# A change to a kernel

A Trainium2 kernel in raw Bass. Each change is traced through the code before it is run; then its result is given, and at the end why.

## The inputs

From the reference program:

~~~python
D_MODEL = 1024
BATCH = 1
SEQ = 1024
DEPTH = 1
CHUNK = 64
BLOCK_Q = 128
N_BRANCH = 4
HEAD_DIM = 64
BRANCH_HEADS = 4
BRANCH_WIDTH = BRANCH_HEADS * HEAD_DIM
LRU_WIDTH = BRANCH_WIDTH
LRU_BLOCKS = BRANCH_HEADS
LRU_BLOCK = LRU_WIDTH // LRU_BLOCKS
LRU_C = 8.0
CONV_W = 4
SB_HEADS = BRANCH_HEADS
SB_WIDTH = BRANCH_WIDTH
GDN_HEADS = BRANCH_HEADS
GDN_WIDTH = BRANCH_WIDTH
RW_HEADS = BRANCH_HEADS
RW_WIDTH = BRANCH_WIDTH
W_LORA = 32
A_LORA = 32
G_LORA = 64
RW_LN_EPS = 64e-5
FFN_DIM = 2816
FFN_CONV_W = 3
EPS = 1e-6
LRU_IN = (LRU_WIDTH, LRU_WIDTH)
SB_IN = (SB_WIDTH, SB_WIDTH, SB_WIDTH)
GDN_IN = (GDN_WIDTH, GDN_WIDTH, GDN_WIDTH, GDN_WIDTH, GDN_HEADS, GDN_HEADS)
RW_IN = (RW_WIDTH, RW_WIDTH, RW_WIDTH, W_LORA, A_LORA, G_LORA)
MIXER_IN = (sum(LRU_IN), sum(SB_IN), sum(GDN_IN), sum(RW_IN))
IN_DIM = sum(MIXER_IN)
kernel_name = "hybrid_gated_parallel_mixer_trunk"
~~~

The reference program's inputs, by name, type and shape:

~~~text
x: float32 [1, 1024, 1024]
c: float32 [1, 1024]
norm1_g: float32 [1, 1024]
norm2_g: float32 [1, 1024]
final_g: float32 [1024]
w_ada: float32 [1, 1024, 6144]
b_ada: float32 [1, 6144]
w_in: float32 [1, 1024, 3208]
lru_conv_w: float32 [1, 4, 256]
lru_conv_b: float32 [1, 256]
lru_w_r: float32 [1, 4, 64, 64]
lru_b_r: float32 [1, 256]
lru_w_i: float32 [1, 4, 64, 64]
lru_b_i: float32 [1, 256]
lru_lambda: float32 [1, 256]
gdn_conv_w: float32 [1, 4, 768]
gdn_a_log: float32 [1, 4]
gdn_dt_bias: float32 [1, 4]
gdn_norm_g: float32 [1, 64]
rw_mu: float32 [1, 896]
rw_w0: float32 [1, 256]
rw_w_up: float32 [1, 32, 256]
rw_a0: float32 [1, 256]
rw_a_up: float32 [1, 32, 256]
rw_g_up: float32 [1, 64, 256]
rw_k_k: float32 [1, 256]
rw_k_a: float32 [1, 256]
rw_r_k: float32 [1, 4, 64]
rw_ln_g: float32 [1, 256]
rw_ln_b: float32 [1, 256]
w_branch: float32 [1, 4, 256, 1024]
w_gate: float32 [1, 4, 1024, 1024]
b_gate: float32 [1, 4, 1024]
w_out: float32 [1, 1024, 1024]
ffn_w_gate: float32 [1, 1024, 2816]
ffn_w_up: float32 [1, 1024, 2816]
ffn_conv_w: float32 [1, 3, 2816]
ffn_w_down: float32 [1, 2816, 1024]
~~~

## The kernel

This version passes the check below. Parts that the changes do not touch are left out, as marked.

~~~python
from contextlib import ExitStack
import numpy as np
import concourse.bass as bass
from concourse import mybir
F32 = mybir.dt.float32
F32R = mybir.dt.float32r
ALU = mybir.AluOpType
ACT = mybir.ActivationFunctionType
P = 128
D = 1024
S = 1024
KT = D // P
HALF = 512
NB = S // P
# ... lines 15 to 59 left out
            UNIT[_unit] = U_MIX + len(U_KIND)
            U_KIND.append(_unit)
        _at += 24 if _kind == "raw" else 30
        JOBS[_i].append((_kind, _k, UNIT[_unit], _at))
    _q = _end
assert _q == 4 * NB and U_MIX + len(U_KIND) == U_BR
# ... lines 66 to 76 stand in the diff
_INV_T = ["rw_Ym", "gd_Ym", "rw_T", "gd_T", "rw_TT", "gd_TT"]
_SUM = ["rw_s", "gd_s", "rw_Yd", "gd_Yd"]
# ... lines 79 to 87 stand in the diff
               + _INV_T * 2 + _INV_T[:2] + ["+rw_kkr", "+rw_gs", "+rw_gs"] + _INV_T[2:] + _INV_T
               + ["rw_Ym", "gd_Ym", "+rw_gm", "+rw_k2", "rw_TT", "gd_TT"]
               + ["new_u", "+rw_bonp"] + ["rw_S"] * 4 + ["gd_S"] * 4
               + ["+rw_ar", "+rw_ar", "+rw_km", "new_u", "+rw_bm", "+rw_tl", "+rw_tl"] + ["rw_S"] * 4 + ["gd_S"] * 4
               + ["gd_oz", "+gd_kn", "+gd_kq", "+gd_dtm"]),
# ... lines 93 to 120 left out
M = {n: i for i, n in enumerate(MASKS)}
CHUNK_MASKS = ["tri", "strict", "nstrict", "neg", "lv1", "lv1T", "lv2", "lv4", "lv8", "lv16", "lv32", "ident"]
CM = {n: len(MASKS) * P + i * CHUNK for i, n in enumerate(CHUNK_MASKS)}
MSK_TILES = len(MASKS) + len(CHUNK_MASKS) * CHUNK // P
def mask_table():
    r = np.arange(P)[:, None]
    c = np.arange(P)[None, :]
    same = (r // CHUNK) == (c // CHUNK)
# ... lines 129 to 131 left out
    for s in (1, 2, 4, 8, 16, 32):
        t[f"lv{s}"] = (r // (2 * s) == c // (2 * s)) & (r % (2 * s) >= s) & (c % (2 * s) < s)
# ... lines 134 to 139 left out
def program(nc, a, out):
    ctx = ExitStack()
    with ctx:
        def sb(name, shape, dt=F32):
            return ctx.enter_context(nc.sbuf_tensor(name, shape, dt))
# ... lines 145 to 147 left out
        def sem(name):
            name = group_of.get(name, name)
            if name not in sems:
                sems[name] = ctx.enter_context(nc.semaphore(name))
            return sems[name]
        def done(label, i):
            group = group_of[label]
            assert (label, i) == ORDER[group][emitted[group]], (label, i, ORDER[group][emitted[group]])
            emitted[group] += 1
            return sem(label)
        def at(label, i, nth=None):
            places = [n for n, e in enumerate(ORDER[group_of[label]]) if e == (label, i)]
            return places[-1 if nth is None else nth - 1] + 1
# ... lines 161 to 172 left out
        state = sb("state", [P, 2, 2, P])
        tk = sb("tk", [P, 6, 32])
# ... lines 175 to 183 left out
        rw_dec = sb("rw_dec", [P, 2, 4])
# ... lines 185 to 200 left out
        mbank = ctx.enter_context(nc.psum_tensor("mbank", [P, 4, HALF], F32))
        gb = [gbank[:, i, :] for i in range(4)]
        mb = [mbank[:, i, :] for i in range(4)]
# ... lines 204 to 223 left out
        rw, gd = {}, {}
# ... lines 225 to 242 left out
        uw, u_all = room("uw", 512), room("u", 512)
# ... lines 244 to 268 left out
        SQ_F, ACC_F, RSTD_F = 9, 12, 13
# ... lines 270 to 304 left out
        def terms(prod, up, gate):
# ... lines 306 to 389 left out
                sp.wait_ge(sem("gated"), i * 4 + 4)
# ... lines 391 to 419 left out
            sp.wait_ge(sem("r3"), at("r3", NB - 1))
# ... lines 421 to 423 left out
                    sp.wait_ge(sem("gated"), 4 * NB)
# ... lines 425 to 471 left out
        def _(pool):
# ... lines 473 to 558 left out
            for hf in range(2):
                for m in range(1, 7 - hf):
                    acc = fa[:, ACC_F, hf * HALF:(hf + 1) * HALF]
# ... lines 562 to 567 left out
        def _(pe):
# ... lines 569 to 573 left out
                    pe.wait_ge(sem("sq"), k + 1)
# ... lines 575 to 707 left out
            def gates(i, upto):
                while at_mm[i] < upto:
                    kind, k, u, end = next(job for job in JOBS[i] if job[3] > at_mm[i])
                    n, hf = divmod(k, 2)
                    length = 24 if kind == "raw" else 30
                    q = at_mm[i] - (end - length)
                    if q == 0 and hf == 0:
                        pe.wait_ge(sem("w_split"), u + 1)
                    if q < 24:
                        if q == 0:
                            pe.wait_ge(sem(f"gb{2 * hf}_read"), u)
                        step = min(upto - at_mm[i], 24 - q)
                        mm = gemm(2 * hf, u % 2, hf, h_hi, h_lo, KT, q, q + step)
                        if q + step == 24:
                            mm.then_inc(sem(f"gb{2 * hf}_full"), 1)
                    else:
                        if q == 24 and i * 4 + k == 0:
                            for nm, c_ in (("lru_hi", 2), ("lru_lo", 2), ("sb_hi", 8), ("sb_lo", 8)):
                                pe.wait_ge(sem(nm), c_)
                        elif q == 24:
                            pe.wait_ge(sem("gated"), i * 4 + k)
                        step = min(upto - at_mm[i], 30 - q)
                        mm = gemm(1, u % 2, hf, ra[:, 4 * n:4 * n + 2], ra[:, 4 * n + 2:4 * n + 4], 2, q - 24,
                                  q - 24 + step, KT * P)
                        if q + step == 30:
                            mm.then_inc(sem("gb1_full"), 1)
                    at_mm[i] += step
# ... lines 735 to 773 left out
            pe.wait_ge(sem("tk_g"), 1)
# ... lines 775 to 777 left out
            def key_norm(i):
                pe.wait_ge(sem("rw_sq"), at("rw_sq", i))
                pe.matmul(gb[3][:, 0:256], m_("bd"), rw["rn"], start=True, stop=True).then_inc(done("rw_p2", i), 1)
            def gd_norm(i):
                pe.wait_ge(sem("gd_sq"), at("gd_sq", i))
                pe.wait_ge(sem("rw_ln"), at("rw_ln", i))
                pe.matmul(gb[3], m_("bd"), gd["sq"], start=True, stop=True).then_inc(done("gd_g1", i), 1)
            def gd_sums(i):
                pe.wait_ge(sem("gd_bb"), at("gd_bb", i))
# ... lines 787 to 791 left out
                last.then_inc(done("gd_g2", i), 1)
# ... lines 793 to 798 left out
            def output_sums(i):
                pe.wait_ge(sem("rw_y"), at("rw_y", i))
# ... lines 801 to 804 left out
            def output_squares(i):
                pe.wait_ge(sem("rw_y2"), at("rw_y2", i))
                pe.matmul(gb[3][:, 256:512], m_("bd"), rw["y2"], start=True, stop=True).then_inc(done("rw_m2", i), 1)
            for i in range(NB):
                ar_i = ars[i % 2]
                FILL_S1, FILL_INV, FILL_LAST, FILL_STATE = FILL_OF[i]
                chunks = (slice(0, 64), slice(64, 128))
                def heads(bank, lhs, rhs, signal=None, off=0, first=None):
                    for h in range(4):
                        hc = slice(h * 64, h * 64 + 64)
                        for c in chunks:
                            mm = pe.matmul(mb[bank][c, off + h * 64:off + h * 64 + 64], lhs[c, hc],
                                           m_("ident")[c, c] if rhs is None else rhs[c, hc],
                                           start=True if first is None else first and h == 0, stop=True,
                                           skip_group_check=first is not None)
# ... lines 820 to 856 left out
                pe.wait_ge(sem("rw_tokBK"), at("rw_tokBK", i))
                pe.wait_ge(sem("rw_tokVA"), at("rw_tokVA", i))
# ... lines 859 to 866 left out
                if i:
                    pe.wait_ge(sem("rw_yc"), at("rw_yc", i - 1))
                    pe.wait_ge(sem("gd_lno"), at("gd_lno", i - 1))
# ... lines 870 to 875 left out
                pe.wait_ge(sem("gd_eg"), at("gd_eg", i))
# ... lines 877 to 889 left out
                for t in range(2):
                    last = pe.transpose(mb[1][:, (2 + t) * P:(3 + t) * P], gd["acc"][:, (4 + t) * P:(5 + t) * P], m_("ident"))
# ... lines 892 to 894 left out
                gates(i, FILL_S1[2])
                pe.wait_ge(sem("rw_x"), at("rw_x", i))
                c0, c1 = chunks
                def inv_product(bank, lhs, rhs, h, src, dst, s_=None, upper=0):
                    hc = slice(h * 64, h * 64 + 64)
                    o_, r_ = bank[dst, hc], rhs[src, hc]
                    if s_:
                        o_, r_ = halves(o_, s_, upper), halves(r_, s_, upper)
                    return pe.matmul(o_, lhs[src, hc], r_, start=True, stop=True)
                for lv in range(5):
                    size = 2 << lv
                    wide = None if lv == 0 else size
                    pe.wait_ge(sem("gd_T"), at("gd_T", i, lv + 1))
# ... lines 908 to 912 left out
                    mm.then_inc(done("inv_Y", i), 1)
                    gates(i, FILL_INV[lv])
                    pe.wait_ge(sem("gd_Ym"), at("gd_Ym", i, lv + 1))
                    if lv:
                        pe.wait_ge(sem("gd_TT"), at("gd_TT", i, lv))
                    if lv < 4:
                        for h in range(4):
                            inv_product(gb[3], gd["TT"], gd["Y"], h, c0, c0, size)
                            inv_product(mb[1], rw["TT"], rw["Y"], h, c1, c0, size)
                            inv_product(mb[1], rw["TT"], rw["Y"], h, c0, c1, size)
                            mm = inv_product(gb[3], gd["TT"], gd["Y"], h, c1, c1, size)
                        mm.then_inc(done("inv_Z", i), 1)
                    for h in range(4):
                        for n_, b_ in enumerate((rw, gd)):
                            bank = mb[2][:, 256 * n_:256 * n_ + 256]
                            inv_product(bank, b_["Y"], b_["TT"], h, c0, c0, size, 1)
                            mm = inv_product(bank, b_["Y"], b_["TT"], h, c1, c1, size, 1)
                    mm.then_inc(done("inv_ZT", i), 1)
# ... lines 931 to 950 stand in the diff
                        pe.wait_ge(sem("gd_S"), at("gd_S", i, 4))
                    elif i:
                        pe.wait_ge(sem("gd_S"), at("gd_S", i - 1))
                    else:
# ... lines 955 to 969 stand in the diff
                            for e, r in enumerate((0, 64)):
# ... lines 971 to 976 stand in the diff
                    for nm, terms, s_bank in (("rw", ((rw["tokBK"][R, 0:256], rw["u"]), (rw["tokBK"][R, 256:512], rw["tokVA"])), mb[0]),
                                              ("gd", ((gd["kd"][R, :], gd["u"]),), mb[1])):
                        for t in range(2):
                            for n_, (key, val) in enumerate(terms):
                                for r in (0, 64):
                                    hc = slice(t * P + r, t * P + r + 64)
                                    last = pe.matmul(s_bank[r:r + 64, hc], key[:, hc], val[R, hc],
# ... lines 984 to 1015 stand in the diff
            def branch_product(t):
                m, br = divmod(t, 2)
                un, c = m // 2, m % 2 * 512 + br * 256
                hi, lo = (w_hi[:, un, :], w_lo[:, un, :]) if un < 2 else (h_hi[:, 4 + un, :], h_lo[:, 4 + un, :])
                if t % 4 == 0:
# ... lines 1021 to 1023 left out
                else:
                    pe.wait_ge(sem("gated"), 4 * NB + t - 1)
# ... lines 1026 to 1032 left out
            def first_out_tile(k):
                if k == 0:
                    pe.wait_ge(sem("w_split"), U_OUT + 1)
                    pe.wait_ge(sem("rw_rno"), at("rw_rno", NB - 1))
# ... lines 1037 to 1050 left out
            pe.wait_ge(sem("gated"), 6 * NB - 1)
# ... lines 1052 to 1056 left out
            pe.wait_ge(sem("gated"), 6 * NB)
# ... lines 1058 to 1085 left out
            def product(p_, bank, count, pos, opens, ready=None):
                hi, lo = ring(pos)
                pe.wait_ge(sem("s_lo"), count + 1)
                for j in range(4):
# ... lines 1090 to 1093 left out
                    for which, (w, r) in enumerate(((hi, r_hi), (hi, r_lo), (lo, r_hi))):
                        mm = pe.matmul(bank, w[:, c], r, start=opens and j == 0 and which == 0, stop=j == 3 and which == 2,
                                       skip_group_check=True)
                mm.then_inc(sem("prod"), 1)
            def std_part(t, hf, k):
                for up in range(2):
# ... lines 1100 to 1104 left out
                    for which, (w, r) in enumerate(((hi, h_hi), (hi, h_lo), (lo, h_hi))):
                        mm = pe.matmul(std_bank(t, up, hf), w[:, c], r[:, k, cols], start=k == 0 and which == 0, stop=k == KT - 1 and which == 2,
                                       skip_group_check=True)
# ... lines 1108 to 1233 left out
        def _(act):
# ... lines 1235 to 1247 left out
                act.activation(fa[:, 8 + 2 * (k % 2) if k else 9, :], fa[:, k, :], ACT.Square).then_inc(sem("sq"), 1)
# ... lines 1249 to 1284 left out
            def lru_out_hi(c):
                act.wait_ge(sem("lru_o"), c + 1)
                act.activation(ra[:, c, :], fa[:, 12, :], ACT.Copy).then_inc(sem("lru_hi"), 1)
# ... lines 1288 to 1298 left out
            act.activation(fa[:, 3, :], fa[:, 11, :], ACT.Copy).then_inc(sem("c_moved"), 1)
            act.wait_ge(sem("c_moved"), 1)
            def in_read(j):
# ... lines 1302 to 1309 left out
                act.activation(fa[:, e_slot(u), hf * HALF:(hf + 1) * HALF], gb[2 * hf], ACT.Copy).then_inc(
# ... lines 1311 to 1313 left out
            for i in range(4):
                act.wait_ge(sem("v_turned"), i + 1)
                act.activation(vtok[:, i * HALF:(i + 1) * HALF], mb[i], ACT.Copy).then_inc(sem("v_copied"), 1)
# ... lines 1317 to 1340 left out
            def sb_copy(n):
# ... lines 1342 to 1346 left out
                act.activation(fa[:, 14 + n % 2, 0:keys], mbank[:, 2:4, :].rearrange("p b s -> p (b s)")[:, 0:keys],
                               ACT.Copy).then_inc(sem("sb_turned_read"), 1)
            def sb_hi(n):
# ... lines 1350 to 1352 left out
                act.activation(ra[:, 4:6, b * P:(b + 1) * P], gb[bank][:, 0:256].rearrange("p (c s) -> p c s", c=2),
                               ACT.Copy).then_inc(sem("sb_hi"), 1)
            def lora_read(n):
# ... lines 1356 to 1362 left out
                else:
                    act.activation(dst, gb[2] if hf else mb[3], ACT.Copy).then_inc(sem("lora_read"), 1)
# ... lines 1365 to 1425 left out
            act.activation(tk[:, 1, :].rearrange("p (b h) -> p b h", h=4), abt[:].rearrange("p (b h) -> p b h", h=8)[:, :, 4:8],
                           ACT.Sigmoid).then_inc(sem("tk_act"), 1)
            act.preload_act_table_set("natural_log_exp_and_others")
            act.wait_ge(sem("softplus_abs"), 2)
            softplus_act(2, 32)
            act.activation(ea[:], par[:, PAR["alog"]], ACT.Exp).then_inc(sem("ea"), 1)
            gate_raw(1)
            act.wait_ge(sem("tk_sums"), 1)
# ... lines 1434 to 1442 stand in the diff
                act.wait_ge(sem("rw_gm"), at("rw_gm", i))
                act.activation(rw["ex0"], rw["gm"], ACT.Exp, scale=-E_HALF).then_inc(done("rw_ex", i), 1)
                act.wait_ge(sem("rw_ex"), at("rw_ex", i, 1))
# ... lines 1446 to 1457 stand in the diff
                act.activation(rw["rn"], rw["rn"], ACT.Exp, scale=-0.5).then_inc(done("rw_rn", i), 1)
            def prep_gd_root(i):
                act.wait_ge(sem("gd_g1"), at("gd_g1", i))
                act.activation(gd["rn"], gb[3], ACT.Ln, bias=eps[:, 0:1]).then_inc(done("gd_ln", i), 1)
                act.wait_ge(sem("gd_ln"), at("gd_ln", i))
                act.activation(gd["rn"], gd["rn"], ACT.Exp, scale=-0.5).then_inc(done("gd_rn", i), 1)
# ... lines 1464 to 1469 stand in the diff
            prep_gd_root(0)
            prep_gd_decay(0)
            gate_raw(3)
            def gd_out_root(i):
                act.wait_ge(sem("gd_m"), at("gd_m", i))
                act.activation(gd["rno"], mb[1][:, 256:512], ACT.Ln, bias=eps[:, 0:1], scale=1.0 / HEAD).then_inc(done("gd_lno", i), 1)
                act.wait_ge(sem("gd_lno"), at("gd_lno", i))
                act.activation(gd["rno"], gd["rno"], ACT.Exp, scale=-0.5).then_inc(done("gd_rno", i), 1)
            def rw_out_square(i):
                act.wait_ge(sem("rw_yc"), at("rw_yc", i))
                act.activation(rw["y2"], rw["yc"], ACT.Square).then_inc(done("rw_y2", i), 1)
            def rw_out_root(i):
                act.wait_ge(sem("rw_m2"), at("rw_m2", i))
                act.activation(rw["u"], gb[3][:, 256:512], ACT.Ln, bias=eps[:, 1:2], scale=1.0 / HEAD).then_inc(done("rw_lno", i), 1)
                act.wait_ge(sem("rw_lno"), at("rw_lno", i))
                act.activation(rw["u"], rw["u"], ACT.Exp, scale=-0.5).then_inc(done("rw_rno", i), 1)
            for i in range(NB):
                ahead = i < NB - 1
                late = LATE_MIX[i]
                f_state = FILL_OF[i][3]
                mixes = [n for n, job in enumerate(JOBS[i]) if job[0] == "mix"]
                raws = [(job[1], job[3]) for job in JOBS[i][mixes[-1] + 1:]]
                def raw_gates(lo, hi):
                    for q, end in raws:
                        if lo < end <= hi:
                            gate_raw(q)
                def gate_sig(job):
                    n, hf = divmod(job, 2)
                    act.wait_ge(sem(f"gb{2 * hf}_full"), UNIT[("mix", i, n)] + 1)
                    if i * 4 + job:
                        act.wait_ge(sem("gated"), i * 4 + job)
                    act.activation(sig, gb[2 * hf], ACT.Sigmoid, bias=pc("b_gate", 8 * n + i)).then_inc(sem(f"gb{2 * hf}_read"), 1)
                def last_o_hi(n, made, o_):
                    act.wait_ge(sem(made), at(made, NB - 1))
                    act.activation(ra[:, 4 * n:4 * n + 2, O_COLS:], t2(o_), ACT.Copy).then_inc(sem("o_hi"), 1)
                act.wait_ge(sem("rw_p5"), at("rw_p5", i))
                act.activation(rw["tokBK"], mb[2], ACT.Copy).then_inc(done("rw_tokBK", i), 1)
                act.wait_ge(sem("rw_p4"), at("rw_p4", i))
                act.activation(rw["tokVA"], mb[3], ACT.Copy).then_inc(done("rw_tokVA", i), 1)
# ... lines 1509 to 1514 left out
                act.activation(gd["eg"], gb[3][:, 0:256], ACT.Exp).then_inc(done("gd_eg", i), 1)
# ... lines 1516 to 1522 left out
                else:
                    gate_sig(0)
                act.wait_ge(sem("rw_r1"), at("rw_r1", i))
                act.activation(rw["x"], mb[3][:, 0:256], ACT.Copy).then_inc(done("rw_x", i), 1)
                for job in range(0 if late else 1, 4 if FULL[i] else 3):
# ... lines 1528 to 1535 stand in the diff
                if ahead:
                    prep_decay(i + 1)
                    prep_norms(i + 1)
                else:
                    act.wait_ge(sem("gb1_full"), 4 * NB)
# ... lines 1541 to 1564 stand in the diff
                gate = fa[:, GATE_TILE + t % 4, :]
                act.activation(gate, gate, ACT.Sigmoid).then_inc(sem("gate_set"), 1)
            for t in range(4):
                raw_gate(t)
            for k in range(KT):
                act.wait_ge(sem("mixed"), 2 * k + 2)
                act.activation(h_hi[:, k, :], fa[:, k, :], ACT.Copy).then_inc(sem("mixed_hi"), 1)
                for t in range(2 * k + 4, min(2 * k + 6, 16)):
                    raw_gate(t)
            def square(m):
# ... lines 1575 to 1577 left out
                act.activation(fa[:, SQ + m % 2 if m else ACC, :], fa[:, m, :], ACT.Square).then_inc(sem("sq"), 1)
            def last_square(m, hf):
# ... lines 1580 to 1582 left out
                act.activation(fa[:, SQ + m % 2, c], fa[:, m, c], ACT.Square).then_inc(sem("sq"), 1)
# ... lines 1584 to 1589 left out
            def slot_hi(count, pos, src, used, made=None, landed=None):
# ... lines 1591 to 1596 left out
                act.activation(ring(pos)[0], src, ACT.Copy).then_inc(sem("s_hi"), 1)
# ... lines 1598 to 1641 left out
            def std_gate(t, hf):
# ... lines 1643 to 1648 left out
                act.activation(std_g[t][:, c], bank, ACT.Copy).then_inc(sem("c12"), 1)
# ... lines 1650 to 1654 left out
            def std_act_hi(t, hf):
                c = slice(hf * HALF, (hf + 1) * HALF)
                act.wait_ge(sem("act_mul"), 2 * hf + t + 1)
                act.activation(ffn_a[:, t, c], std_c[t][:, c], ACT.Copy).then_inc(sem("act_hi"), 1)
            def c12(made, odd):
                act.wait_ge(sem("prod"), made)
                act.activation(G[:, UP], banks(odd)[0], ACT.Copy).then_inc(sem("c12"), 1)
            def c21(made, odd):
                act.wait_ge(sem("prod"), made)
                act.activation(U[:, LO], banks(odd)[1], ACT.Copy).then_inc(sem("c21"), 1)
            def r2(made, odd, into):
                act.wait_ge(sem("prod"), made)
                act.activation(into, banks(odd)[1], ACT.Copy).then_inc(sem("r2"), 1)
# ... lines 1668 to 1670 left out
            def act_hi(t, odd):
                act.wait_ge(sem("act_mul"), t + 3)
                act.activation(ffn_a[:, odd, :], C, ACT.Copy).then_inc(sem("act_hi"), 1)
# ... lines 1674 to 1836 left out
        def _(dve):
            for k in range(1, 4):
                dve.wait_ge(sem("sq"), k + 1)
# ... lines 1840 to 1881 left out
            def softplus(nth, y, n, out_ap):
                st = sp_t[:, :, 0:n]
# ... lines 1884 to 1941 left out
            for c in range(2):
                x_, u_ = fa[:, c, :], fa[:, 12, :]
# ... lines 1944 to 2042 left out
                                     ALU.mult).then_inc(sem("tk_g"), 1)
# ... lines 2044 to 2047 left out
            st = {"n": 0, "seen": 0}
# ... lines 2049 to 2077 left out
            def prep_bonus(i):
                dve.wait_ge(sem("rw_ex"), at("rw_ex", i, 3))
# ... lines 2080 to 2083 left out
            def prep_decayed(i):
                ar = ars[i % 2].rearrange("p (t w c) -> p t w c", t=2, w=2)
                dve.wait_ge(sem("rw_rn"), at("rw_rn", i))
# ... lines 2087 to 2100 left out
            def prep_gd(i):
                dve.wait_ge(sem("gd_rn"), at("gd_rn", i))
                dve.tensor_tensor(gd["kn"], gd["acc"][:, 256:512], gd["rn"][:, 256:512], ALU.mult).then_inc(done("gd_kn", i), 1)
                dve.scalar_tensor_tensor(kbq[:, :, 1, :], t2(gd["acc"][:, 0:256]), HEAD ** -0.5, t2(gd["rn"][:, 0:256]),
                                         ALU.mult, ALU.mult).then_inc(done("gd_kq", i), 1)
                dve.wait_ge(sem("gd_g2"), at("gd_g2", i))
# ... lines 2107 to 2118 left out
            def gd_output(i):
                dve.wait_ge(sem("gd_rno"), at("gd_rno", i))
                dve.wait_ge(sem("gd_oz"), at("gd_oz", i))
                dve.tensor_tensor(gd["o"], gd["o"], gd["rno"], ALU.mult).then_inc(done("gd_o", i), 1)
            def rw_output(i):
                dve.wait_ge(sem("rw_rno"), at("rw_rno", i))
# ... lines 2125 to 2139 left out
            for i in range(NB):
                ahead = i < NB - 1
                def gated(job):
                    n, hf = divmod(job, 2)
                    dve.wait_ge(sem(f"gb{2 * hf}_read"), UNIT[("mix", i, n)] + 1)
                    dve.wait_ge(sem("gb1_full"), i * 4 + job + 1)
                    m_half = mix[:, hf * HALF:(hf + 1) * HALF]
                    if n == 0:
                        if hf == 0 and i:
                            dve.wait_ge(sem("mix_stored"), 16 * i)
                        dve.tensor_tensor(m_half, sig, gb[1], ALU.mult).then_inc(sem("gated"), 1)
                    else:
                        k = did(dve.tensor_tensor(sig, sig, gb[1], ALU.mult))
                        after(k)
                        dve.tensor_tensor(m_half, m_half, sig, ALU.add).then_inc(sem("gated"), 1)
                def first_blocks(nm, b_, turned, signal, add):
                    T, TT = b_["T"], b_["TT"]
# ... lines 2157 to 2164 left out
                    k2 = did(dve.tensor_tensor(t64(TT), over4("ident"), t64(TT), ALU.add if nm == "rw" else ALU.subtract))
# ... lines 2166 to 2171 left out
                dve.tensor_tensor(eo(rw["rkt"]), both(0)[:, :, 1], eo_mask("tri"), ALU.mult).then_inc(done("rw_akt", i), 1)
# ... lines 2173 to 2176 left out
                dve.wait_ge(sem("gd_eg"), at("gd_eg", i))
                did(dve.tensor_tensor(t2(gd["qd"]), kbq[:, :, 1, :], t2(gd["eg"]), ALU.mult))
                dve.wait_ge(sem("rw_p7"), at("rw_p7", i))
                dve.tensor_tensor(eo(rw["ltr"]), mbank[:, 2:4, 256:384].rearrange("p b (t c) -> p b t c", t=2), eo_mask("nstrict"),
                                  ALU.mult).then_inc(done("rw_ltr", i), 1)
                dve.tensor_tensor(eo(rw["TT"]), both(2)[:, :, 0], eo_mask("lv1T"), ALU.mult).then_inc(done("rw_ltr", i), 1)
                dve.tensor_tensor(eo(rw["rbt"]), both(2)[:, :, 1], eo_mask("tri"), ALU.mult).then_inc(done("rw_ltr", i), 1)
# ... lines 2184 to 2188 left out
                dve.tensor_tensor(eo(gd["qkt"]), both(0, 256)[:, :, 1], eo(gd["dt"]), ALU.mult).then_inc(done("gd_qkt", i), 1)
                dve.wait_ge(sem("rw_ltr"), at("rw_ltr", i, 2))
                first_blocks("rw", rw, mbank[:, 0:2, 0:P].rearrange("p b (t c) -> p b t c", t=2), "rw_p8", ALU.add)
# ... lines 2192 to 2195 left out
                if i and not LATE_MIX[i]:
                    gated(0)
                dve.wait_ge(sem("gd_g4"), at("gd_g4", i))
                dve.tensor_tensor(h64(gd["vb"]), h64(mb[1][:, 256:512]), per_head(i, 1, 64), ALU.mult).then_inc(done("gd_tok", i), 1)
                dve.tensor_tensor(h64(gd["kbe"]), h64(mb[1][:, 0:256]), per_head(i, 4, 64), ALU.mult).then_inc(done("gd_tok", i), 1)
                dve.tensor_tensor(h64(gd["kd"]), h64(mb[1][:, 0:256]), per_head(i, 3, 64), ALU.mult).then_inc(sem("pblk_read"), 1)
                dve.wait_ge(sem("gd_qkt"), at("gd_qkt", i))
                first_blocks("gd", gd, t64(mb[2][:, 0:256]), "gd_g6", ALU.subtract)
                if i and LATE_MIX[i]:
                    gated(0)
                for lv in range(5):
                    size = 2 << lv
# ... lines 2208 to 2218 stand in the diff
                        if i == 0:
                            gated(1)
                        elif not LATE_MIX[i]:
                            gated(2)
                    if lv == 2 and ahead:
                        prep_keys(i + 1)
                    if lv == 4 and ahead:
                        prep_key_scale(i + 1)
                    if lv < 4:
                        dve.wait_ge(sem("inv_Z"), at("inv_Z", i, lv + 1))
                        for nm, b_, bank in (("rw", rw, mb[1]), ("gd", gd, gb[3])):
                            T = halves(b_["T"], size, 0)
                            dve.tensor_tensor(T, T, halves(bank[:, 0:256], size, 0), ALU.subtract).then_inc(done(f"{nm}_T", i), 1)
                    dve.wait_ge(sem("inv_ZT"), at("inv_ZT", i, lv + 1))
                    for nm, b_, off in (("rw", rw, 0), ("gd", gd, 256)):
                        TT = halves(b_["TT"], size, 1)
                        dve.tensor_tensor(TT, TT, halves(mb[2][:, off:off + 256], size, 1), ALU.subtract).then_inc(done(f"{nm}_TT", i), 1)
                def new_values(par_):
                    R = slice(64 * par_, 64 * par_ + 64)
                    dve.wait_ge(sem("ws"), at("ws", i, par_ + 1))
                    dve.tensor_copy(u_all[R, :].rearrange("p (q e c) -> p e q c", e=2, c=64),
                                    (mbank[R, 1:3, 256:512] if par_ else mbank[R, 2:0:-1, 256:512]).rearrange("p e (q c) -> p e q c", c=64)).then_inc(done("new_u", i), 1)
                def next_state(par_):
                    for nm, st_, s_bank in (("rw", 0, mb[0]), ("gd", 1, mb[1])):
                        dve.wait_ge(sem(f"{nm}_s"), at(f"{nm}_s", i, par_ + 1))
                        for t in range(2):
                            for r in (0, 64):
                                e_ = t * P + 64 * par_ + 63
                                decay = rw_dec[r:r + 64, i % 2, 2 * t + par_:2 * t + par_ + 1] if nm == "rw" else gd["eg"][r:r + 64, e_:e_ + 1]
                                dve.scalar_tensor_tensor(state[r:r + 64, st_, t, r:r + 64], state[r:r + 64, st_, t, r:r + 64],
# ... lines 2249 to 2254 left out
                if FULL[i]:
                    gated(3)
                elif LATE_MIX[i]:
                    gated(2)
                new_values(0)
                if ahead:
# ... lines 2261 to 2263 left out
                dve.wait_ge(sem("rw_dec"), at("rw_dec", i))
# ... lines 2265 to 2287 left out
            def gate_times_branch(t):
                dve.wait_ge(sem("gate_set"), t + 1)
                dve.wait_ge(sem("br_full"), t + 1)
                dve.tensor_tensor(fa[:, GATE_TILE + t % 4, :], fa[:, GATE_TILE + t % 4, :],
                                  gbank[:, 2 * (t % 2):2 * (t % 2) + 2, :].rearrange("p b s -> p (b s)"), ALU.mult).then_inc(sem("gated"), 1)
            def add_to_mix(t):
# ... lines 2294 to 2296 left out
                dve.wait_ge(sem("gated"), 4 * NB + t + 1)
# ... lines 2298 to 2308 left out
            def add_squares(m):
                dve.wait_ge(sem("sq"), KT + m + 1)
# ... lines 2311 to 2318 left out
            def slot_sum(k, tmp, pair, landed, tmp_free=None):
                x_, y_, op = pair
# ... lines 2321 to 2324 left out
                dve.tensor_tensor(tmp, x_, y_, op).then_inc(sem("s_sum"), 1)
# ... lines 2326 to 2331 left out
            def add_last_squares(m, hf):
                c = slice(hf * HALF, (hf + 1) * HALF)
                nth = half_pos(m, hf) - 13
                dve.wait_ge(sem("sq"), KT + 7 + nth)
# ... lines 2336 to 2379 left out
            def std_conv2(t, hf):
                C_, G_ = std_c[t], std_g[t]
                dve.wait_ge(sem("c12"), 4 * hf + 2 * t + 2)
                a_, b_ = (1, HALF) if hf == 0 else (HALF, S)
                dve.scalar_tensor_tensor(C_[:, a_:b_], G_[:, a_ - 1:b_ - 1], pc("ffn_cw", 3 * t + 1), C_[:, a_:b_], ALU.mult,
                                         ALU.add).then_inc(sem("conv_tap"), 1)
            def std_conv3(t, hf):
                C_, G_ = std_c[t], std_g[t]
                dve.wait_ge(sem("conv_tap"), 18 + 2 * hf + t + 1)
                a_, b_ = (2, HALF) if hf == 0 else (HALF, S)
# ... lines 2390 to 2539 left out
            def last_tile(t, made):
                cw = kept(1)
                def half_conv(hf, tap):
                    a_, b_ = (tap, HALF) if hf == 0 else (HALF, S)
# ... lines 2544 to 2696 left out
    lru, sbw, gdn, rw = w[:, :512], w[:, 512:1280], w[:, 1280:2312], w[:, 2312:]
# ... lines 2698 to 2743 left out
~~~

## The check

Each version is built for the chip and then run in the instruction-level simulator with its race detector on. The run must end, and the outputs must be finite and agree with the reference within bounds. A version can fail by a data race, a semaphore race, a deadlock, NaN or inf, wrong values, a read of memory that it has not written, or a refusal by the build. The simulator fills memory that was never written with NaN and refuses most reads of bytes that still belong to an earlier tile. The race detector takes semaphore waits and drains, with what follows from them, as order. Queue order serves between TensorE's matmuls and transposes, except in the row-tile case below; on another engine it does not order a compute instruction's write after an earlier compute instruction's read, whatever the distance. It also counts as data races, when nothing orders them, two engines on one PSUM bank and 32-partition quadrant, reads included; two matmuls from different row tiles of one tiling mode into one bank and quadrant; and two Pool instructions in which different Q7 cores both read or both write the same 16 partitions, the cores being counted from each operand's start partition. A wait on an engine's compute instruction covers its earlier compute instructions. Most reads of SBUF or PSUM bytes last written under another tensor's name are refused, padding included.

## Change 1, to the kernel above

~~~diff
--- before.py
+++ after.py
@@ -66,11 +66,11 @@
 FULL = [RAW_PER_BLOCK[_i] == 4 for _i in range(NB)]
 LATE_MIX = [JOBS[_i][0][0] == "raw" for _i in range(NB)]
 FILL_TAIL, FILL_PRE = (6, 12, 18, 24), (48, 64, 76, 92, 110)
-FILL = {False: ((20, 44, 62), (73, 83, 93, 103, 113), 124, (136, 146, 158, 170, 192)),
-        True: ((20, 44, 62), (74, 86, 96, 108, 118), 128, (138, 146, 156, 168, 192)),
-        "first": ((130, 152, 170), (182, 194, 208, 222, 236), 248, (258, 268, 282, 298, 336)),
-        "full": ((20, 44, 62), (74, 84, 96, 108, 120), 132, (144, 154, 168, 184, 216)),
-        "last": ((20, 44, 62), (74, 84, 96, 108, 118), 124, (134, 142, 154, 170, 184, 200, 216))}
+FILL = {False: ((24, 50, 72), (84, 94, 104, 116, 128), 140, (156, 192)),
+        True: ((24, 50, 72), (84, 94, 104, 116, 126), 138, (154, 192)),
+        "first": ((134, 158, 176), (188, 200, 214, 227, 242), 257, (280, 336)),
+        "full": ((24, 50, 72), (84, 94, 104, 116, 130), 144, (164, 216)),
+        "last": ((24, 50, 72), (84, 94, 104, 116, 128), 140, (156, 180, 200, 216))}
 FILL_OF = [FILL["first" if _i == 0 else "last" if _i == NB - 1 else "full" if FULL[_i] else LATE_MIX[_i]] for _i in range(NB)]
 E_HALF = float(np.exp(-0.5))
 _INV_P = ["inv_Y", "inv_Z", "inv_ZT"]
@@ -79,9 +79,9 @@
 EVENTS = {
     "products": (["-rw_m1", "-gd_m", "rw_p6", "rw_p5", "rw_p4", "gd_g3", "rw_p7", "rw_p8", "rw_p3", "gd_g5", "-rw_m2", "rw_r1", "gd_g4", "gd_g6"]
                  + _INV_P * 4 + ["inv_Y", "inv_ZT", "r3"]
-                 + ["ws"] + _SUM + ["+rw_p2", "ws", "+gd_g1"] + _SUM + ["+gd_g2"]),
-    "functions": (["rw_tokBK", "rw_tokVA", "-gd_lno", "-gd_rno", "-rw_y2", "gd_eg", "-rw_lno", "-rw_rno", "rw_x", "uw"]
-                  + ["+rw_sq", "+rw_ex", "+rw_ex", "+rw_ex", "+rw_dec", "+gd_sq", "+gd_bb", "+rw_ln", "+rw_rn"]
+                 + ["ws", "+rw_p2"] + _SUM + ["ws", "+gd_g1"] + _SUM + ["+gd_g2"]),
+    "functions": (["rw_tokBK", "rw_tokVA", "-gd_lno", "-gd_rno", "-rw_y2", "gd_eg", "-rw_lno", "-rw_rno", "rw_x"]
+                  + ["+rw_sq", "+gd_sq", "+gd_bb", "uw", "uw", "+rw_ex", "+rw_ex", "+rw_ex", "+rw_dec", "+rw_ln", "+rw_rn"]
                   + ["+gd_ln", "+gd_rn", "rw_y", "gd_y2", "+gd_dt"]),
     "values": (["-rw_yc", "rw_akt", "rw_akt", "gd_kb", "-gd_o", "rw_ltr", "rw_ltr", "rw_ltr", "gd_ltr", "gd_qkt", "rw_T", "-rw_o", "rw_bon",
                 "gd_tok", "gd_tok", "gd_T"]
@@ -931,20 +931,20 @@
                 gates(i, FILL_LAST)
                 def u_bank(e, par_):
                     return mb[2 if e == par_ else 1]
-                for nm, off, b_, rhs, key in (("rw", 0, rw, rw["x"], rw["tokVA"][:, 256:512]), ("gd", 256, gd, gd["vb"], gd["kbe"])):
-                    pe.wait_ge(sem("gd_TT"), at("gd_TT", i, 5))
-                    for h in range(4):
-                        u_ = 256 + off // 2 + h // 2 * 64
-                        for c in chunks:
-                            pe.matmul(u_bank(h % 2, c.start // 64)[c, u_:u_ + 64], b_["TT"][c, h * 64:h * 64 + 64], rhs[c, h * 64:h * 64 + 64],
-                                      start=nm == "rw" and h < 2, stop=True, skip_group_check=True)
+                pe.wait_ge(sem("gd_TT"), at("gd_TT", i, 5))
+                for off, b_, key in ((0, rw, rw["tokVA"][:, 256:512]), (256, gd, gd["kbe"])):
                     for h in range(4):
                         r, o_ = 64 * (h % 2), off // 2 + h // 2 * 64
                         for c, bank in zip(chunks, (0, 3)):
                             last = pe.matmul(mb[bank][r:r + 64, o_:o_ + 64], key[c, h * 64:h * 64 + 64],
                                              b_["TT"][c, h * 64:h * 64 + 64], start=True, stop=True)
                 last.then_inc(done("r3", i), 1)
-                gates(i, FILL_STATE[0])
+                for nm, off, b_, rhs in (("rw", 0, rw, rw["x"]), ("gd", 256, gd, gd["vb"])):
+                    for h in range(4):
+                        u_ = 256 + off // 2 + h // 2 * 64
+                        for c in chunks:
+                            pe.matmul(u_bank(h % 2, c.start // 64)[c, u_:u_ + 64], b_["TT"][c, h * 64:h * 64 + 64], rhs[c, h * 64:h * 64 + 64],
+                                      start=nm == "rw" and h < 2, stop=True, skip_group_check=True)
                 def from_state(par_):
                     R = slice(64 * par_, 64 * par_ + 64)
                     if par_:
@@ -955,15 +955,6 @@
                         pe.wait_ge(sem("zero_set"), 5)
                     if par_ == 0:
                         pe.wait_ge(sem("uw"), at("uw", i))
-                    if par_:
-                        pe.wait_ge(sem("gd_Yd"), at("gd_Yd", i, 1))
-                    for nm, st, yb in (("gd", 1, 3), ("rw", 0, 2)):
-                        for t in range(2):
-                            y_ = slice(t * P + 64 * par_, t * P + 64 * par_ + 64)
-                            for r in (0, 64):
-                                q_ = ar_i[r:r + 64, t * 256 + P + 64 * par_:t * 256 + P + 64 * par_ + 64] if nm == "rw" else gd["qd"][r:r + 64, y_]
-                                pe.matmul(mb[yb][r:r + 64, y_], state[r:r + 64, st, t, r:r + 64], q_,
-                                          start=nm == "gd" and par_ == 0 and t == 0, stop=True, skip_group_check=True)
                     for st in range(2):
                         for t in range(2):
                             w_, u_ = par_ * 256 + st * P + t * 64, 256 + st * P + t * 64
@@ -971,6 +962,15 @@
                                 last = pe.matmul(u_bank(e, par_)[R, u_:u_ + 64], uw[r:r + 64, w_:w_ + 64], state[r:r + 64, st, t, r:r + 64],
                                                  start=False, stop=True, skip_group_check=True)
                     last.then_inc(done("ws", i), 1)
+                    if par_:
+                        pe.wait_ge(sem("gd_Yd"), at("gd_Yd", i, 1))
+                    for nm, st, y0 in (("gd", 1, 0), ("rw", 0, 256)):
+                        for t in range(2):
+                            y_ = slice(t * P + 64 * par_, t * P + 64 * par_ + 64)
+                            for r in (0, 64):
+                                q_ = ar_i[r:r + 64, t * 256 + P + 64 * par_:t * 256 + P + 64 * par_ + 64] if nm == "rw" else gd["qd"][r:r + 64, y_]
+                                pe.matmul(mb[3][r:r + 64, y0 + y_.start:y0 + y_.stop], state[r:r + 64, st, t, r:r + 64], q_,
+                                          start=nm == "gd" and par_ == 0 and t == 0, stop=True, skip_group_check=True)
                 def to_state(par_):
                     R = slice(64 * par_, 64 * par_ + 64)
                     pe.wait_ge(sem("new_u"), at("new_u", i, par_ + 1))
@@ -984,32 +984,30 @@
                                                      start=n_ == 0 and (nm == "rw" or par_ == 1), stop=n_ == len(terms) - 1,
                                                      skip_group_check=nm == "gd")
                         last.then_inc(done(f"{nm}_s", i), 1)
-                    for nm, terms, yb in (("rw", ((rw["u"], rw["rbt"]), (rw["tokVA"], rw["rkt"])), 2), ("gd", ((gd["u"], gd["qkt"]),), 3)):
+                    for nm, terms, y0 in (("rw", ((rw["u"], rw["rbt"]), (rw["tokVA"], rw["rkt"])), 256), ("gd", ((gd["u"], gd["qkt"]),), 0)):
                         for t in range(2):
                             for lhs, rhs in terms:
                                 for r in (0, 64):
                                     hc, c = slice(t * P + r, t * P + r + 64), t * P + 64 * par_
-                                    last = pe.matmul(mb[yb][r:r + 64, c:c + 64], lhs[R, hc], rhs[R, hc], start=False, stop=True,
+                                    last = pe.matmul(mb[3][r:r + 64, y0 + c:y0 + c + 64], lhs[R, hc], rhs[R, hc], start=False, stop=True,
                                                      skip_group_check=True)
                         last.then_inc(done(f"{nm}_Yd", i), 1)
                 from_state(0)
-                gates(i, FILL_STATE[1])
-                to_state(0)
                 if i < NB - 1:
                     key_norm(i + 1)
-                gates(i, FILL_STATE[2])
+                to_state(0)
+                gates(i, FILL_STATE[0])
                 from_state(1)
                 if i < NB - 1:
                     gd_norm(i + 1)
-                gates(i, FILL_STATE[3])
                 to_state(1)
                 if i < NB - 1:
                     gd_sums(i + 1)
-                gates(i, FILL_STATE[4])
+                gates(i, FILL_STATE[1])
             output_sums(NB - 1)
-            gates(NB - 1, FILL_STATE[5])
+            gates(NB - 1, FILL_STATE[2])
             output_squares(NB - 1)
-            gates(NB - 1, FILL_STATE[6])
+            gates(NB - 1, FILL_STATE[3])
             pe.wait_ge(sem("gated"), 4 * NB)
             for hf in range(2):
                 pe.wait_ge(sem(f"gb{2 * hf}_read"), U_BR)
@@ -1434,9 +1432,16 @@
             act.activation(tk[:, 2, :], mb[1][:, 0:32], ACT.Copy).then_inc(sem("tk_act"), 1)
             act.activation(tk[:, 3, :], mb[1][:, 32:64], ACT.Exp).then_inc(sem("tk_act"), 1)
             act.activation(tk[:, 5, :], mb[1][:, 0:32], ACT.Exp).then_inc(sem("tk_act"), 1)
-            def prep_decay(i):
+            def prep_squares(i):
                 act.wait_ge(sem("rw_kkr"), at("rw_kkr", i))
                 act.activation(rw["rn"], rw["kkr"], ACT.Square).then_inc(done("rw_sq", i), 1)
+                act.activation(gd["sq"], gd["acc"][:, 0:512], ACT.Square).then_inc(done("gd_sq", i), 1)
+                c = slice(4 * i, 4 * i + 4)
+                act.wait_ge(sem("tk_g"), 1)
+                act.activation(gd["bb"].rearrange("p (k h c) -> p k h c", k=2, c=64),
+                               tk[:, 0:2, c].rearrange("p k (h o) -> p k h o", o=1).to_broadcast([P, 2, 4, 64]),
+                               ACT.Copy).then_inc(done("gd_bb", i), 1)
+            def prep_decay(i):
                 act.wait_ge(sem("rw_gs"), at("rw_gs", i, 2))
                 act.activation(rw["ex1"], rw["gs"], ACT.Exp, scale=-E_HALF).then_inc(done("rw_ex", i), 1)
                 act.activation(rw["exn"], rw["gs"], ACT.Exp, scale=E_HALF).then_inc(done("rw_ex", i), 1)
@@ -1446,12 +1451,6 @@
                 act.activation(rw_dec[:, i % 2, :], rw["ex1"].rearrange("p (c s) -> p c s", s=CHUNK)[:, :, CHUNK - 1],
                                ACT.Copy).then_inc(done("rw_dec", i), 1)
             def prep_norms(i):
-                act.activation(gd["sq"], gd["acc"][:, 0:512], ACT.Square).then_inc(done("gd_sq", i), 1)
-                c = slice(4 * i, 4 * i + 4)
-                act.wait_ge(sem("tk_g"), 1)
-                act.activation(gd["bb"].rearrange("p (k h c) -> p k h c", k=2, c=64),
-                               tk[:, 0:2, c].rearrange("p k (h o) -> p k h o", o=1).to_broadcast([P, 2, 4, 64]),
-                               ACT.Copy).then_inc(done("gd_bb", i), 1)
                 act.wait_ge(sem("rw_p2"), at("rw_p2", i))
                 act.activation(rw["rn"], gb[3][:, 0:256], ACT.Ln, bias=eps[:, 0:1]).then_inc(done("rw_ln", i), 1)
                 act.wait_ge(sem("rw_ln"), at("rw_ln", i))
@@ -1464,6 +1463,7 @@
             def prep_gd_decay(i):
                 act.wait_ge(sem("gd_dtm"), at("gd_dtm", i))
                 act.activation(gd["dt"], gd["dt"], ACT.Exp).then_inc(done("gd_dt", i), 1)
+            prep_squares(0)
             prep_decay(0)
             prep_norms(0)
             gate_raw(2)
@@ -1528,8 +1528,11 @@
                     gate_sig(job)
                 if FULL[i]:
                     act.preload_act_table_set("natural_log_exp_and_others")
+                if ahead:
+                    prep_squares(i + 1)
                 act.wait_ge(sem("r3"), at("r3", i))
-                act.activation(uw.rearrange("p (c n) -> p c n", c=2), mbank[:, 0::3, 0:256], ACT.Copy).then_inc(done("uw", i), 1)
+                for n, bank in enumerate((0, 3)):
+                    act.activation(uw[:, n * 256:(n + 1) * 256], mb[bank][:, 0:256], ACT.Copy).then_inc(done("uw", i), 1)
                 if not FULL[i]:
                     gate_sig(3)
                     act.preload_act_table_set("natural_log_exp_and_others")
@@ -1541,24 +1544,22 @@
                     for n in range(2):
                         act.wait_ge(sem(f"o_in{n}"), 16)
                         act.activation(ra[:, 4 * n:4 * n + 2, 0:O_COLS], o_room[n], ACT.Copy).then_inc(sem("o_hi"), 1)
-                raw_gates(0, f_state[2])
+                raw_gates(0, f_state[0])
                 if ahead:
                     prep_gd_root(i + 1)
-                raw_gates(f_state[2], f_state[3])
-                act.wait_ge(sem("rw_Yd"), at("rw_Yd", i, 2))
-                act.activation(rw["y"], mb[2][:, 0:256], ACT.Copy).then_inc(done("rw_y", i), 1)
                 act.wait_ge(sem("gd_Yd"), at("gd_Yd", i, 2))
+                act.activation(rw["y"], mb[3][:, 256:512], ACT.Copy).then_inc(done("rw_y", i), 1)
                 act.activation(gd["y2"], mb[3][:, 0:256], ACT.Square).then_inc(done("gd_y2", i), 1)
                 if ahead:
                     prep_gd_decay(i + 1)
-                raw_gates(f_state[3], f_state[4])
+                raw_gates(f_state[0], f_state[1])
             gd_out_root(NB - 1)
             rw_out_square(NB - 1)
-            raw_gates(f_state[4], f_state[5])
+            raw_gates(f_state[1], f_state[2])
             last_o_hi(0, "gd_o", gd["o"])
             rw_out_root(NB - 1)
             last_o_hi(1, "rw_o", rw["o"])
-            raw_gates(f_state[5], f_state[6])
+            raw_gates(f_state[2], f_state[3])
             act.preload_act_table_set("sigmoid_and_others")
             def raw_gate(t):
                 act.wait_ge(sem(f"sig_in{t % 4}"), 16 * (t // 4 + 1))
@@ -2208,11 +2209,10 @@
                     dve.wait_ge(sem("inv_Y"), at("inv_Y", i, lv + 1))
                     for nm, b_, bank in (("rw", rw, 0), ("gd", gd, 3)):
                         dve.tensor_tensor(t64(b_["Y"]), t64(mb[bank][:, 0:256]), over4(f"lv{size}"), ALU.mult).then_inc(done(f"{nm}_Ym", i), 1)
-                    if lv == 1:
-                        if i == 0:
-                            gated(0)
-                        elif not LATE_MIX[i]:
-                            gated(1)
+                    if lv == 0 and not LATE_MIX[i]:
+                        gated(1)
+                    if lv == 1 and i == 0:
+                        gated(0)
                     if lv == 2 and i and LATE_MIX[i]:
                         gated(1)
                     if lv == 3:
~~~

### Trace

1. Inventory of the hunks.
 - `FILL`: new fill points. The state tuples shrink from 5 to 2 entries, and from 7 to 4 for "last". PE gate matmuls on gb0, gb1, gb2.
 - `EVENTS`: `+rw_p2` moves before the first `_SUM`; `+rw_sq`, `+gd_sq`, `+gd_bb` move before `uw`, which becomes two events.
 - PE: the `r3` products (mb0, mb3, columns 0:256) now precede the u products (mb1, mb2, columns 256:512). The latter now follow `done("r3", i)`.
 - `from_state`: the Y matmuls move behind the `ws` increment, and rw's Y moves from mb2 to mb3[256:512].
 - `to_state`: Y targets are all in mb3. `key_norm` moves before `to_state(0)`.
 - ACT: `prep_squares` is split off and runs before the `r3` wait. `uw` is copied in two instructions. `rw["y"]` is read from mb3. The `f_state` indices change.
 - DVE: `gated(1)` moves to lv 0 for blocks that are not late.

2. Event order. PE emits `ws`, `rw_p2`, then `rw_s, gd_s, rw_Yd, gd_Yd`, `ws`, `gd_g1`, the same four, `gd_g2`. That equals the new list. ACT emits `rw_sq, gd_sq, gd_bb, uw, uw`, three `rw_ex`, `rw_dec`, `rw_ln, rw_rn`, also equal. The asserts of `done` hold on the printed entries.

3. Do the fills deadlock? In a block that is not late the mix jobs end at 30, 60, 90, 120. Job 2's branch part begins at 84 and waits for `gated` 4i+2. FILL_INV[0] is 84, so it is not reached at lv 0. FILL_INV[1] is 94 and reaches it at lv 1, where DVE has passed `gated(1)` at lv 0, whose `gb1_full` was met at 60 <= 72. Job 3's branch part at 114 is reached by 116 at lv 3, after `inv_Y` has been signalled, and `gated(2)` sits in lv 3. No cycle.

4. Late block: the jobs end at 54, 84, 114, 144. Branch starts after job 0's are 78 (reached at lv 0, `gated(0)` precedes the loop), 108 (lv 3, `gated(1)` at lv 2) and 138. FILL_LAST is 138 and stops just short. Block 0's total of 336 is 9 raws and 4 mixes. The job list is not printed; six leading raws are the only count with which the old fills and the printed DVE order do not block. Branch starts are then 168, 198, 228, 258, against fills 176, 200 (lv 1, with `gated(0)` there), 242 (lv 4, `gated(1)` at lv 3) and 257. These fit.

5. Block 0, ACT: `gate_sig(3)` needs the main part that ends at 258, now issued only in FILL_STATE[0] = 280, after `to_state(0)`. PE needs `uw`, `rw_sq` and `new_u` 1 before that. ACT makes the first two before `gate_sig(3)`, and DVE's `new_values(0)` does not need it. Closed.

6. Earlier `key_norm` on gb3[0:256]: the last DVE reader is the lv 3 `gd_T` subtraction. PE waited `at("gd_T", i, 5)` before lv 4. Closed.
 `prep_squares` writes `gd["sq"]` and `gd["bb"]` sooner. Whether those rooms alias others, and what makes `gd["acc"]` ready, stands in lines left out.

7. The moved r3 products: mb0 and mb3 were last read by DVE's lv 4 `Ym`. The wait `at("gd_TT", i, 5)` follows those on DVE and covers them. ACT then reads mb0 and mb3 while PE writes the u products to mb1 and mb2, so the banks are disjoint.

8. What follows the u products? The call `from_state(0)` issues `ws` matmuls into the same u columns. First the row tiles.
 - A u product has `b_["TT"][c, ...]` as stationary operand and `u_bank(h % 2, c.start // 64)[c, ...]` as output. For h = 1 or 3 and c = 0:64 the bank is mb1, output partitions 0-63, row tile 0.
 - A `ws` matmul with `par_` = 0, e = 1, r = 64 has `uw[64:128, ...]` as stationary operand and outputs to `u_bank(1, 0)[0:64, ...]`: mb1, partitions 0-63, row tile 64.
 These are two different row tiles of one mode (K = 64, M = 64) in one bank and in quadrants 0 and 1.

9. Does a wait lie between them? In block i > 0 PE waits for `gd_S` of block i-1, in block 0 for `zero_set`; both are older than these u products. Then comes `pe.wait_ge(sem("uw"), at("uw", i))`. ACT's `uw` follows `act.wait_ge(sem("r3"), at("r3", i))`. Before the change `done("r3", i)` came after the u products, so that chain showed them complete. Now `last.then_inc(done("r3", i), 1)` precedes them, and the chain covers only the r3 products. The `gates(i, FILL_STATE[0])` call in between is gone too. Queue order alone remains. The Trainium skill's PSUM page states that different row tiles may not access one bank at the same time and that software must synchronise them. The check takes no queue order across row tiles of one tiling mode in one bank and quadrant, so this is a data race, already in block 0.

10. Y in mb3: `from_state(0)` with r = 64 reads `state[64:128, ...]` (row tile 64) and writes mb3[64:128]. `to_state(0)` with R = 0:64 and r = 64 reads `lhs[0:64, ...]` (row tile 0) and writes mb3[64:128] as well. The wait of `to_state` is `new_u` 1, which DVE makes after `ws` 1. Before, the Y matmuls preceded `ws` and were covered. Now they come after it. `key_norm` adds only a wait for `rw_sq`, from ACT, which never waited on those Y matmuls. A second unordered pair. For `par_` = 1 the wait `at("gd_Yd", i, 1)` orders `from_state(1)` after `to_state(0)`, but `to_state(1)` against `from_state(1)`'s Y is open again; of the waits in between, `gd_norm`'s `gd_sq` and `rw_ln` do not cover it either.

11. Are the ACT reads of Y ordered? `gd_Yd` 2 is the last increment of the group, so mb3 is complete before `rw["y"]` and `gd["y2"]` are read. In mb3 `start` is set only for gd, `par_` = 0, t = 0, once per quadrant; the rw columns find clear bits and overwrite. The values would be right.

12. Weighing. Fills and event lists hold together. The first fault met is step 9, u product against `ws` in mb1 in block 0, then step 10 in mb3. Both are on every schedule, since no semaphore orders the pairs. The forecast is a data race reported by the detector.

Verdict before the run: it fails with a data race (chance of passing: 4 in 100).

### Result

The version failed with a data race.

~~~text
PsumBankConflict: PSUM bank conflict (core 0): PE WRITE(mbank) and the earlier PE WRITE(mbank) both use PSUM bank 5, partitions 0-31, and nothing orders them: the earlier instruction is PE instruction #2367 and engine PE is only synchronized with PE instructions through #2352. PSUM collision: two Tensor Engine matmuls from different row tiles (stationary operands at SBUF partitions 0 and 64, tiling mode 64x64) write the same PSUM bank quadrant (partitions 0-63 and 0-63) without ordering. The PE array runs different row tiles of one tiling mode concurrently; on trn2 this is NRT error 1004 (PSUM_COLLISION) at 4 or more fp32 columns per matmul and silently wrong sums at 1-2 columns.
Prior Instruction I-4254 :  PE Matmult out=[dt.float32@mbank_set+960:[[2048, 64], [1, 64]]] in=[dt.float32@fa_set+17344:[[20480, 64], [1, 64]], dt.float32@fa_set+18368:[[20480, 64], [1, 64]]] start_tensor_calc=False stop_tensor_calc=True tile_size=(64, 64) tile_position=(0, 0) 
Current Instruction I-4259 :  PE Matmult out=[dt.float32@mbank_set+768:[[2048, 64], [1, 64]]] in=[dt.float32@state_set+32832:[[512, 64], [1, 64]], dt.float32@fa_set+1329920:[[20480, 64], [1, 64]]] start_tensor_calc=False stop_tensor_calc=True tile_size=(64, 64) tile_position=(64, 0) 
~~~

## Trying a fix

Step 9: #2367, I-4259 at tile_position (64, 0), is the `ws` matmul; I-4254 at (0, 0) is a u product, in bank 5. Step 10's mb3 pairs share the slip. The repair signals `r3` again after the u products, for the second `uw` copy, and signals Y before `to_state` adds.

~~~diff
--- before.py
+++ after.py
@@ -79,6 +79,6 @@
 EVENTS = {
     "products": (["-rw_m1", "-gd_m", "rw_p6", "rw_p5", "rw_p4", "gd_g3", "rw_p7", "rw_p8", "rw_p3", "gd_g5", "-rw_m2", "rw_r1", "gd_g4", "gd_g6"]
-                 + _INV_P * 4 + ["inv_Y", "inv_ZT", "r3"]
-                 + ["ws", "+rw_p2"] + _SUM + ["ws", "+gd_g1"] + _SUM + ["+gd_g2"]),
+                 + _INV_P * 4 + ["inv_Y", "inv_ZT", "r3", "r3"]
+                 + ["ws", "y_st", "+rw_p2"] + _SUM + ["ws", "y_st", "+gd_g1"] + _SUM + ["+gd_g2"]),
     "functions": (["rw_tokBK", "rw_tokVA", "-gd_lno", "-gd_rno", "-rw_y2", "gd_eg", "-rw_lno", "-rw_rno", "rw_x"]
                   + ["+rw_sq", "+gd_sq", "+gd_bb", "uw", "uw", "+rw_ex", "+rw_ex", "+rw_ex", "+rw_dec", "+rw_ln", "+rw_rn"]
@@ -944,6 +944,7 @@
                         u_ = 256 + off // 2 + h // 2 * 64
                         for c in chunks:
-                            pe.matmul(u_bank(h % 2, c.start // 64)[c, u_:u_ + 64], b_["TT"][c, h * 64:h * 64 + 64], rhs[c, h * 64:h * 64 + 64],
-                                      start=nm == "rw" and h < 2, stop=True, skip_group_check=True)
+                            last = pe.matmul(u_bank(h % 2, c.start // 64)[c, u_:u_ + 64], b_["TT"][c, h * 64:h * 64 + 64], rhs[c, h * 64:h * 64 + 64],
+                                             start=nm == "rw" and h < 2, stop=True, skip_group_check=True)
+                last.then_inc(done("r3", i), 1)
                 def from_state(par_):
                     R = slice(64 * par_, 64 * par_ + 64)
@@ -970,6 +971,7 @@
                             for r in (0, 64):
                                 q_ = ar_i[r:r + 64, t * 256 + P + 64 * par_:t * 256 + P + 64 * par_ + 64] if nm == "rw" else gd["qd"][r:r + 64, y_]
-                                pe.matmul(mb[3][r:r + 64, y0 + y_.start:y0 + y_.stop], state[r:r + 64, st, t, r:r + 64], q_,
-                                          start=nm == "gd" and par_ == 0 and t == 0, stop=True, skip_group_check=True)
+                                last = pe.matmul(mb[3][r:r + 64, y0 + y_.start:y0 + y_.stop], state[r:r + 64, st, t, r:r + 64], q_,
+                                                 start=nm == "gd" and par_ == 0 and t == 0, stop=True, skip_group_check=True)
+                    last.then_inc(done("y_st", i), 1)
                 def to_state(par_):
                     R = slice(64 * par_, 64 * par_ + 64)
@@ -985,4 +987,5 @@
                                                      skip_group_check=nm == "gd")
                         last.then_inc(done(f"{nm}_s", i), 1)
+                    pe.wait_ge(sem("y_st"), at("y_st", i, par_ + 1))
                     for nm, terms, y0 in (("rw", ((rw["u"], rw["rbt"]), (rw["tokVA"], rw["rkt"])), 256), ("gd", ((gd["u"], gd["qkt"]),), 0)):
                         for t in range(2):
@@ -1531,6 +1534,6 @@
                 if ahead:
                     prep_squares(i + 1)
-                act.wait_ge(sem("r3"), at("r3", i))
                 for n, bank in enumerate((0, 3)):
+                    act.wait_ge(sem("r3"), at("r3", i, n + 1))
                     act.activation(uw[:, n * 256:(n + 1) * 256], mb[bank][:, 0:256], ACT.Copy).then_inc(done("uw", i), 1)
                 if not FULL[i]:
~~~

The second `uw` copy now proves the u products complete before `ws`, and `y_st` proves each state part of Y complete before `to_state` adds to mb3. The lists gain events in the order of issue, so the counts follow. No cycle arises, since neither signal needs a later wait. The remaining risk is left-out code: rooms written sooner by `prep_squares` or the first `uw` copy, and other readers of mb3. Chance of passing: 66 in 100.

The patched version passed the check.

The run confirms that both orders satisfy the check; it was not run on a chip, and no run tested `y_st` alone. The cause misassigns a number: "the earlier instruction is PE instruction #2367", so #2367 is the u product I-4254, not `ws`. The patch cures the fault but adds more order than needed: the second `uw` copy loses its overlap with the u products. A wait by PE on the second `r3`, with both `uw` copies waiting only for the first, would keep it.

## Why change 1 failed

The deciding rule stands in the message and on the Trainium skill's PSUM page: two row tiles of one tiling mode may not write one bank and quadrant unordered, and disjoint columns do not help. Before the change the u products stood ahead of `r3`, so the `uw` wait covered them. A chip could meet the fault: where the two matmuls overlap in time, at 64 fp32 columns the page gives collision error 1004.

The trace in hindsight. The forecast was right, and steps 8 and 9 decided it. Step 10's second pair, the Y matmuls against those of `to_state` in mb3, was not reached by the failing run. By the code it is equally unordered, for both values of `par_`, and the patched version orders it with `y_st`. The pass of the patched version settles, for the simulator, the fills, the event order and the aliasing doubt of step 6, with the later ACT work again behind the u products. Step 4's six leading raws were inferred from the old fills and the printed DVE order, since the job lines are left out, and step 6 left the rooms of `gd["sq"]` and `gd["bb"]` open.

To carry over. When a semaphore increment or a group of TensorE matmuls is moved, list which later matmuls relied on that increment through another engine's wait. Check each pair of one tiling mode in one PSUM bank and quadrant whose stationary operands start at different row tiles, since queue order does not serve there.
